# A change to a kernel

A Trainium2 kernel in raw Bass. Each change is traced through the code before it is run; then its result is given, and at the end why.

## The inputs

From the reference program:

~~~python
D_MODEL = 1024
BATCH = 1
SEQ = 512
DEPTH = 1
D_MIX = D_MODEL
ATT_WIDTH = D_MIX // 2
POOL_WIDTH = D_MIX - ATT_WIDTH
HEAD_DIM = 64
N_HEADS = ATT_WIDTH // HEAD_DIM
IDX_HEADS = 4
IDX_DIM = 64
IDX_ROPE_DIM = 32
INDEX_TOPK = 256
POOL_WINDOWS = (2, 4, 8, 16)
N_POOL_GROUPS = len(POOL_WINDOWS)
POOL_CH = POOL_WIDTH // N_POOL_GROUPS
D_FF = 2816
ROPE_THETA = 10000.0
NORM_EPS = 1e-6
Q_BLOCK = 128
IN_SPLITS = (ATT_WIDTH, ATT_WIDTH, ATT_WIDTH, IDX_HEADS * IDX_DIM, IDX_DIM, IDX_HEADS, POOL_WIDTH)
IN_COLS = sum(IN_SPLITS)
GRID_W = 64
CTX_LEN = 256
A_HEADS = 8
A_KV_HEADS = 2
A_GROUPS = A_HEADS // A_KV_HEADS
B_HEADS = 8
B_KV_HEADS = 2
B_GROUPS = B_HEADS // B_KV_HEADS
WINDOW = 128
BLOCK = 128
CONV_WIDTH = 3
LN_EPS = 1e-5
QK_EPS = 1e-6
N_MOD = 6
DEEPNORM_ALPHA = (2.0 * DEPTH) ** 0.25
DEEPNORM_BETA = (8.0 * DEPTH) ** -0.25
OFF_QA = 0
OFF_KA = OFF_QA + A_HEADS * HEAD_DIM
OFF_VA = OFF_KA + A_KV_HEADS * HEAD_DIM
OFF_QB = OFF_VA + A_KV_HEADS * HEAD_DIM
def setup_inputs(seed=0):
    out = dict(first_inputs(seed))
    for name, value in second_inputs(seed + 1).items():
        if name != "x":
            out[name + "_2"] = value
    return out
def setup_inputs(seed=0):
    import zlib
    import numpy as np
    out = dict(_drawn_inputs(seed))
    spreads = {}
    factors = {'ffn1_norm': 4.541,
     'mix_norm': 3.858,
     'q_norm': 8.0,
     'k_norm': 8.0,
     'ffn2_norm': 7.579,
     'ctx_2': 8.0,
     'c_ctx_2': 4.854,
     'b_mod_2': 6.121,
     'b_in_2': 8.0,
     'attn_sink_2': 8.0,
     'q_norm_g_2': 8.0,
     'k_norm_g_2': 8.0,
     'w_branch_a_2': 2.715,
     'w_branch_b_2': 3.194,
     'ln1_b_2': 2.873,
     'conv_b_2': 8.0,
     'ln2_b_2': 2.851}
    for name, (base, spread) in spreads.items():
        noise = np.random.default_rng([zlib.crc32(name.encode()), seed]).standard_normal(out[name].shape)
        drawn = base * np.exp(spread * noise) if base else spread * noise
        out[name] = jnp.asarray(drawn.astype(out[name].dtype))
    for name, factor in factors.items():
        out[name] = (out[name] * factor).astype(out[name].dtype)
    return out
~~~

## The kernel

This version passes the check below. Parts that the changes do not touch are left out, as marked.

~~~python
from contextlib import ExitStack
import numpy as np
import concourse.bass as bass
from concourse import mybir
F32 = mybir.dt.float32
F32R = mybir.dt.float32r
I32 = mybir.dt.int32
ALU = mybir.AluOpType
ACT = mybir.ActivationFunctionType
AX_X = mybir.AxisListType.X
P = 128
D = 1024
S = 512
KT = D // P
ST = S // P
FF = 2816
# ... lines 17 to 22 stand in the diff
NKV = 2
IDX_HEADS, IDX_DIM, IDX_ROT = 4, 64, 32
IDX_COLS = IDX_HEADS * IDX_DIM + IDX_DIM + IDX_HEADS
# ... lines 26 to 29 left out
RMS_EPS, QK_EPS, LN_EPS = 1e-6, 1e-6, 1e-5
IDX_SCALE = (IDX_HEADS ** -0.5) * (IDX_DIM ** -0.5)
ALPHA = 2.0 ** 0.25
NEG = -1e30
# ... lines 34 to 39 stand in the diff
_at = 0
for _name, _w in (("ident", P), ("causal", P), ("band", 7 * P), ("inv_count", 16),
                  ("cos1", ST * DH), ("sin1", ST * DH), ("cosi", ST * IDX_ROT), ("sini", ST * IDX_ROT),
# ... lines 43 to 46 left out
VEC = {"ffn1_norm": (0, 0, 8), "mix_norm": (0, 8, 8), "ffn2_norm": (0, 16, 8), "b_mod": (0, 24, 48),
       "b_gate": (0, 72, 16), "ln1_g": (0, 88, 8), "ln1_b": (0, 96, 8), "ln2_g": (0, 104, 8),
       "ln2_b": (0, 112, 8), "c": (0, 120, 8), "c_ctx": (1, 0, 8), "pool_scale": (1, 8, 4),
       "conv_b": (1, 12, 44), "conv_w0": (2, 0, 44), "conv_w1": (2, 44, 44), "conv_w2": (3, 0, 44)}
def constants():
    out = np.zeros((P, N_CONST), np.float32)
    row, col = np.arange(P)[:, None], np.arange(P)[None, :]
# ... lines 54 to 59 left out
    before = np.where(col >= row, np.float32(0), neg)
    after = np.where(col <= row, np.float32(0), neg)
    zero = np.zeros((P, P), np.float32)
# ... lines 63 to 67 left out
        for where, half in parts:
# ... lines 69 to 79 left out
class Chain:
    def __init__(self, engine, sem):
        self.engine, self.sem, self.n, self.links = engine, sem, 0, 0
    def link(self, instruction):
        instruction.then_inc(self.sem, 1)
        self.n, self.links = self.n + 1, self.links + 1
        self.engine.wait_ge(self.sem, self.n)
    def loop(self, first, end, per, body):
        if first >= end:
            return
        start, links = self.n, self.links
        if end - first == 1:
            body(first)
        else:
            with self.engine.Fori(first, end) as i:
                self.n = start + (i - first) * per
                body(i)
        assert self.links - links == per, (self.links - links, per)
        self.n = start + (end - first) * per
def loop(engine, first, end, body):
    if end - first == 1:
        body(first)
    elif end > first:
        with engine.Fori(first, end) as i:
            body(i)
# ... lines 105 to 108 left out
def _build(nc, t, stack):
    stages = []
    def stage(name, slabs, width, sources):
        base = sum(s["slabs"] for s in stages)
        dmas = len(sources(0, 0))
        raw = sum(s["slabs"] // SLOTS * s["dmas"] for s in stages)
        stages.append(dict(name=name, slabs=slabs, width=width, sources=sources, base=base,
                           dmas=dmas, raw=raw, its=slabs // SLOTS))
# ... lines 117 to 123 stand in the diff
            stage(f"{name}_down{n}", KT, nf * P, lambda i, j, f0=f0, nf=nf: [
                (0, kview(down[f0 * P:(f0 + nf) * P, :])[:, :, bass.ds((i * 4 + j) * P, P)])])
    def columns(name, w, first, n):
        stage(name, n, SLAB, lambda i, j: [(0, kview(w)[:, :, bass.ds((i * 4 + j) * P + first, P)])])
# ... lines 128 to 149 left out
    stage_of = {s["name"]: s for s in stages}
    nxt = {a["name"]: b for a, b in zip(stages, stages[1:])}
    by_act = {"idx", "pool", "q", "k", "v", "gates"}
    drain_base, totals = {}, {"v": KT, "a": 0}
    for s in stages:
        who = "a" if s["name"] in by_act else "v"
        drain_base[s["name"]] = totals[who]
        totals[who] += s["slabs"]
    def sb(name, cols, dt=F32):
        return stack.enter_context(nc.sbuf_tensor(name, [P, cols], dt))
# ... lines 160 to 163 left out
    def at(name, where, cols, dt=F32):
        room, first = where
        base, size = first_byte[room]
# ... lines 167 to 176 left out
    hidH = at("hidH", ("hid", 0), KT * S, F32R)
    hidL = at("hidL", ("hid", KT * S), KT * S, F32R)
    raw = sb("raw", SLOTS * SLAB)
    wH = sb("wH", SLOTS * SLAB, F32R)
    wL = sb("wL", SLOTS * SLAB, F32R)
# ... lines 182 to 186 left out
    zero = sb("zero", 1)
    rB = at("rB", ("stats", 0), S)
    acc = at("acc", ("stats", S), S)
    sq = at("sq", ("stats", 2 * S), S)
    rn = sb("rn", ST)
    small = sb("small", 4 * 64)
    modc = sb("modc", 48)
# ... lines 194 to 207 left out
    pool_head = sb("pool_head", 16)
    inv_w = sb("inv_w", len(POOL_WINDOWS))
    k_scale = sb("k_scale", ST * NH)
    ssq = sb("ssq", 64)
# ... lines 212 to 217 stand in the diff
    ident = cv("ident")
    def col(name, n):
        g, first, _ = VEC[name]
        return cols[:, bass.ds(n + (g * P + first), 1)]
# ... lines 222 to 264 left out
    h3 = at("h3", ("free", 6 * S), S)
    sq2 = at("sq2", ("free", 4 * S), 2 * S)
    dev = at("dev", ("free", 10 * S), 2 * S)
    ln2_gB = at("ln2_gB", ("kv", 0), D)
    ln2_bB = at("ln2_bB", ("kv", D), D)
    out_nat = at("out_nat", ("free", 8 * S), ST * D)
    ps = stack.enter_context(nc.psum_tensor("ps", [P, 8, 512], F32))
    def sem(name):
        return stack.enter_context(nc.semaphore(name))
# ... lines 274 to 280 left out
    lo_ready = sem("lo_ready")
    slab_done = sem("slab_done")
    drained_v, drained_a = sem("drained_v"), sem("drained_a")
# ... lines 284 to 289 left out
    hid_ready = sem("hid_ready")
    sq_ready = sem("sq_ready")
    acc_done = sem("acc_done")
    row_sum, rn_ready, row_bcast = sem("row_sum"), sem("rn_ready"), sem("row_bcast")
# ... lines 294 to 310 left out
    low_zero = sem("low_zero")
    at_T, at_hi, at_lo = sem("at_T"), sem("at_hi"), sem("at_lo")
    gate_ready = sem("gate_ready")
# ... lines 314 to 321 stand in the diff
                w, off = P * (tile + 1), DH * (head % 2)
                yield dict(W=w,
                           products=[(0, [(qT1[off:off + DH, (head // 2) * S + tile * P:][:, 0:P],
# ... lines 325 to 358 left out
    TURN_BANK = [4, 5, 6, 7, 4, 5] + [n % 8 for n in range(K_TURNS, len(TURNS2))]
    ACC_TOTAL = [KT, 2 * KT, 3 * KT, 5 * KT, 6 * KT]
    MOD_FIRST = {("f1", 1): 0, ("f1", 2): 4, ("f2", 0): 7, ("f2", 1): 11}
    ACT_BEFORE = {"f1": 0, "f2": 2 * KT, "f3": 5 * KT}
    SILU_BEFORE = {f"f{a}_up{n}": NF * (a - 1) + f0 for a in (1, 2) for n, (f0, _) in enumerate(PARTS)}
    LN_STEPS = (("x", 0), ("x", 1), ("x", 2), ("x", 3), ("c", 0), ("d", 0), ("d", 1), ("s", 0),
                ("x", 4), ("d", 2), ("s", 1), ("d", 3), ("s", 2), ("x", 5), ("d", 4), ("s", 3), ("d", 5), ("s", 4),
# ... lines 366 to 374 stand in the diff
    V_TURNS = [sum(nb > 1 for nb in blocks_of[:n]) for n in range(len(blocks_of) + 1)]
    GROUPS1, GROUPS2 = len(group1) // NH, len(group2) // NH
    vec_sources = [("ffn1_norm", t["ffn1_norm"][0]), ("mix_norm", t["mix_norm"][0]), ("ffn2_norm", t["ffn2_norm"][0]),
                   ("b_mod", t["b_mod_2"][0]), ("b_gate", t["b_in_2"][0, 1536:]), ("ln1_g", t["ln1_g_2"][0]),
                   ("ln1_b", t["ln1_b_2"][0]), ("ln2_g", t["ln2_g_2"][0]), ("ln2_b", t["ln2_b_2"][0]),
# ... lines 380 to 383 left out
    def tile(buf, n, w=S):
        return buf[:, bass.ds(n * w, w)]
    def bank(b, w=512, first=0):
        return ps[:, b, first:first + w]
    def turned(n):
        what, branch, h, q = TURNS2[n]
        own, other = (lower, upper) if branch == 0 else (upper, lower)
        src = ps[own, TURN_BANK[n], :].rearrange("p (m s) -> p m s", m=2 if what == "c" else 4)
# ... lines 392 to 397 left out
        src = ps[own, TURN_BANK[n], :]
        return src, high[own, h, CTX:], low[own, h, CTX:], high[other, h, CTX:]
    def out_block(n):
        return out_nat[:, (n % ST) * D + (n // ST) * 512:][:, 0:512]
    block = stack.enter_context(nc.Block())
    def rotate(E, link, v, tmp, heads, groups, half, cos, sin, last=None):
# ... lines 404 to 416 left out
        ins = E.tensor_tensor(v, v, tmp, ALU.add)
# ... lines 418 to 424 left out
        link = chain.link
# ... lines 426 to 432 left out
    def _(sp):
        for half in range(2):
# ... lines 435 to 437 left out
        def slab(st, i, j, first=False):
            if not first:
                sp.wait_ge(lo_ready, (i * 4 + (st["base"] + j - 3)) * 2)
            for c, src in st["sources"](i, j):
                k, n = src.shape[1], src.shape[2]
                dst = raw[:, j * SLAB + c * P:j * SLAB + c * P + k * n].rearrange("p (k n) -> p k n", k=k)
                sp.dma_start(dst, src).then_inc(raw_in[j], 16)
        def slabs(st, first, end):
            def body(i):
                for j in range(SLOTS):
                    slab(st, i, j)
            loop(sp, first, end, body)
        for st in stages:
            begun = 0
            if st["name"] == "f1_up0":
# ... lines 453 to 455 left out
                sp.wait_ge(cleared, 1)
                for name, src in vec_sources[1:]:
                    g, first, n = VEC[name]
                    sp.dma_start(vec_rows[first:first + n, g * P:(g + 1) * P],
                                 src.rearrange("(r c) -> r c", c=P)).then_inc(vec_in, 16)
            if st["name"] == "k":
                sp.wait_ge(mod_cols, 7)
                sp.wait_ge(slab_done, stage_of["idx"]["base"])
                sp.dma_start(pool_w[:].rearrange("c (g d) -> c g d", g=4),
                             t["pool_w"][0].rearrange("g c d -> c g d")).then_inc(misc_in, 16)
            if st["name"] == "f2_up2":
                sp.wait_ge(mod_cols, 12)
                sp.dma_start(bias2[:], t["b_in_2"][0:1, 0:1536].broadcast_to([P, 1536])).then_inc(bias_in, 16)
            if st["name"] == "f3_up1":
                sp.wait_ge(slab_done, stage_of["f3_up0"]["base"])
                sp.dma_start(ln2_gB[:], t["ln2_g_2"].broadcast_to([P, D])).then_inc(gb_in, 16)
# ... lines 472 to 482 stand in the diff
    @block.gpsimd
    def _(pool):
        nc.gpsimd.memset(vec_rows[:], 0.0).then_inc(cleared, 1)
        nc.gpsimd.memset(ones[:], 1.0 / D).then_inc(cleared, 1)
        nc.gpsimd.memset(one[:], 1.0).then_inc(cleared, 1)
        nc.gpsimd.memset(zero[:], 0.0).then_inc(cleared, 1)
        for g, w in enumerate(POOL_WINDOWS):
            nc.gpsimd.memset(inv_w[:, g:g + 1], 1.0 / w).then_inc(cleared, 1)
        def lows(st, i, then=None):
            for j in range(SLOTS):
                a, w = j * SLAB, st["width"]
                for n, b in enumerate((a, a + w // 2)):
                    pool.wait_ge(hi_ready, i * 8 + ((st["base"] + j) * 2 + n + 1))
                    nc.gpsimd.tensor_tensor(wL[:, b:b + w // 2], raw[:, b:b + w // 2], wH[:, b:b + w // 2].bitcast(F32),
                                            ALU.subtract).then_inc(lo_ready, 1)
                if then:
                    then(j)
        chain = Chain(pool, p_step)
        link = chain.link
        G = nc.gpsimd
        def pooling(g):
            u, w = tile(u_pool, g), POOL_WINDOWS[g]
            pool.wait_ge(drained_a, drain_base["pool"] + g + 1)
# ... lines 506 to 508 left out
            src, step, bufs = u, 1, [tB, sq]
            while step < w:
# ... lines 511 to 514 left out
                src, step = dst, 2 * step
# ... lines 516 to 520 left out
            G.tensor_copy(u[:, 0:w - 1], head).then_inc(pooled, 1)
            pool.wait_ge(pooled, g + 1)
        for st in stages:
            if st["name"] == "q":
                lows(st, 0, then=pooling)
            elif st["name"] == "out1":
                pool.wait_ge(k_scaled, 1)
                heads_rotated(G, chain, k1, 1, sq, k_scale[:], k_rot)
                loop(pool, 0, st["its"], lambda i, st=st: lows(st, i))
            else:
                if st["name"] == "merge":
                    pool.wait_ge(q2_rot, 1)
                    pool.wait_ge(lo_ready, (st["base"]) * 2)
                    for low, half in ((kLA, upper), (kLB, lower)):
# ... lines 535 to 554 stand in the diff
            return nc.tensor.matmul(out, a, b, start=first, stop=last)
        def split_product(out, wh, wl, xh, xl, first, last):
            product(out, wh, xh, first, False)
            product(out, wh, xl, False, False)
            return product(out, wl, xh, False, last)
        def row_sums(n):
            pe.wait_ge(acc_done, ACC_TOTAL[n])
# ... lines 562 to 564 left out
        def spread_rows(n):
            pe.wait_ge(rn_ready, n + 1)
# ... lines 567 to 569 left out
        def feature_tiles(name, opH, opL, ready, K=KT, drained=drained_v, after=None, late=None, peel=0, during=None, tail=None,
                          first=None):
            st = stage_of[name]
            def body(i):
                for j in range(SLOTS):
                    pe.wait_ge(lo_ready, (i * 4 + (st["base"] + j + 1)) * 2)
                    pe.wait_ge(drained, i * 4 + (drain_base[name] + j - 3))
                    for k in range(K):
                        if j == 0:
                            pe.wait_ge(ready[0], ready[1] + k + 1)
# ... lines 580 to 584 left out
                    mm.then_inc(slab_done, 1)
# ... lines 586 to 599 left out
        def token_tiles(name, width, bank0, before, after=None):
            st = stage_of[name]
            before()
            for j in range(SLOTS):
# ... lines 604 to 612 left out
                mm.then_inc(slab_done, 1)
# ... lines 614 to 622 left out
        for k in range(KT):
# ... lines 624 to 630 left out
            if k == 0:
                pe.wait_ge(gain_in, 16)
                nc.tensor.transpose(bank(7, KT), vec_rows[0:KT, 0:P], ident[0:KT, 0:KT]).then_inc(gain_T, 1)
        def first_slabs():
            for j, k0, k1, then in ((0, 0, 4, None), (1, 0, 4, vector_turns), (0, 4, 8, None), (1, 4, 8, None),
                                    (2, 0, 8, lambda: spread_rows(0)), (3, 0, 8, None)):
                if k0 == 0:
                    pe.wait_ge(lo_ready, (j + 1) * 2)
                for k in range(k0, k1):
                    if j == 0:
                        pe.wait_ge(act_ready, k + 1)
                    a = j * SLAB + k * P
                    mm = split_product(bank(j), wH[:, a:a + P], wL[:, a:a + P],
                                       actH[:, k * S:(k + 1) * S], actL[:, k * S:(k + 1) * S], k == 0, k == KT - 1)
                if k1 == KT:
# ... lines 646 to 653 stand in the diff
                    context_turn()
# ... lines 655 to 660 stand in the diff
        def norm_hook(n):
            def after(i, j):
                if (i, j) == (0, 0):
# ... lines 664 to 693 left out
        st = stage_of["ctxkv"]
# ... lines 695 to 735 left out
        st = stage_of["pool"]
# ... lines 737 to 756 left out
        for n in range(2 * ST):
            src, q = (q1, k1)[n // ST], n % ST
# ... lines 759 to 831 left out
        def turn2(n):
# ... lines 833 to 838 left out
            if what == "q":
                src = [nat[:, q * 1536 + branch * 768 + (4 * h + m) * DH - branch * DH:] for m in range(4)]
            elif what == "k":
                src = [nat[:, m * 1536 + branch * 768 + ATT + h * DH - branch * DH:] for m in range(ST)]
            else:
                src = [kctx[:, (2 * branch + m % 2) * P + (m // 2) * DH - branch * DH:] for m in range(4)]
# ... lines 845 to 848 left out
        def key_turns(j):
            if j == 0:
                pe.wait_ge(drained_v, drain_base["merge"])
# ... lines 852 to 858 left out
        pe.wait_ge(drained_v, drain_base["proj2"])
# ... lines 860 to 866 left out
        for k in range(KT):
            src = attnA if k < 4 else attnB
# ... lines 869 to 871 left out
        def merge(i):
            for j in range(SLOTS):
                pe.wait_ge(lo_ready, (i * 4 + (stage_of["merge"]["base"] + j + 1)) * 2)
                pe.wait_ge(drained_v, i * 4 + (drain_base["merge"] + j - 3))
                for k in range(KT):
                    if j == 0:
                        pe.wait_ge(act_ready, 4 * KT + KT)
                    a = j * SLAB + k * P
                    mm = split_product(bank(j + 4 * (k // 4)), wH[:, a:a + P], wL[:, a:a + P],
                                       actH[:, k * S:(k + 1) * S], actL[:, k * S:(k + 1) * S], k % 4 == 0, k % 4 == 3)
                mm.then_inc(slab_done, 1)
        loop(pe, 0, 2, merge)
# ... lines 884 to 890 stand in the diff
                mm.then_inc(mean_sum, 1)
# ... lines 892 to 899 stand in the diff
            mm.then_inc(row_sum, 1)
        feature_tiles("out2", hidH, hidL, (hid_ready, 2 * (NF + KT) - KT), peel=1, during=provisional_mean(0))
        moments(0)
        pe.wait_ge(rn_ready, 4)
        for q in range(ST):
# ... lines 905 to 924 stand in the diff
        link = chain.link
        act.dma_start(ident, t["const"][:, 0:P]).then_inc(const_in, 16)
# ... lines 927 to 935 left out
        def split(st, i, j):
# ... lines 937 to 940 left out
            if st["name"] != "f1_up0" or not isinstance(i, int):
                act.wait_ge(slab_done, i * 4 + (st["base"] + j - 3))
            for b in (a, a + w // 2):
                nc.scalar.activation(wH[:, b:b + w // 2], raw[:, b:b + w // 2], ACT.Copy).then_inc(hi_ready, 1)
        def slabs(name, per, drain, finish=None):
            st = stage_of[name]
            def body(i, then, k):
                for j in range(SLOTS):
                    drain(i, j)
                    split(then, k, j)
                if finish:
                    finish(i)
            chain.loop(0, st["its"] - 1, per, lambda i: body(i, st, i + 1))
            links = chain.links
            body(st["its"] - 1, nxt.get(name), 0)
            assert chain.links - links == per
        act.wait_ge(gain_T, 1)
        nc.scalar.activation(gain0[:], bank(7, KT), ACT.Copy).then_inc(gain_ready, 1)
# ... lines 959 to 964 left out
        for n in range(2 * ST):
# ... lines 966 to 968 left out
            nc.scalar.activation((sq, rB)[n % 2][:], xnat[:, q * D + half * 512:][:, 0:512], ACT.Square,
                                 accum_out=ssq[:, n:n + 1]).then_inc(sq_ready, 1)
        act.dma_start(const[:, P:], t["const"][:, P:]).then_inc(tables_in, 16)
        for dst, src in ((gain1[:, 0:DH], t["q_norm"]), (gain1[:, DH:], t["k_norm"]),
                         (gain2[:, 0:DH], t["q_norm_g_2"]), (gain2[:, DH:], t["k_norm_g_2"]),
                         (sink[:, 0:NH], t["attn_sink_2"]),
                         (biasx[:, 0:256], t["b_in_2"][:, 512:768]), (biasx[:, 256:512], t["b_in_2"][:, 1280:1536])):
# ... lines 976 to 982 left out
        def nothing(i, j):
# ... lines 984 to 1011 left out
        def token_stage(name, bank0, into, width, wait=None):
# ... lines 1013 to 1019 left out
            for q in range(ST):
                nc.scalar.activation(into[:, q * width:(q + 1) * width], bank(bank0 + q, width), ACT.Copy,
                                     scale=rn[:, q:q + 1]).then_inc(drained_a, 1)
            split(nxt[name], 0, SLOTS - 1)
        def head_squares(src, n):
            act.wait_ge(drained_a, drain_base[("q", "k")[n]] + 4)
            for q in range(ST):
                for head in range(NH):
                    a = head * DH
                    ins = nc.scalar.activation(rel[:, (q % 2) * S + a:][:, 0:DH], src[:, q * ATT + a:][:, 0:DH],
# ... lines 1030 to 1062 left out
        def attention(units, n0, prob, probT):
            def exps(n):
# ... lines 1065 to 1068 left out
                nc.scalar.activation(p, p, ACT.Exp, scale=-1.0, bias=stat[:, c:c + 1],
                                     accum_out=stat[:, 32 + c:33 + c]).then_inc(probs, 1)
# ... lines 1071 to 1094 left out
        def modulated(i, j):
            m = i * 4 + j
            act.wait_ge(drained_v, i * 4 + (drain_base["f2_down2"] + j + 1))
            nc.scalar.activation(tile(actH, m), tile(x, m), ACT.Identity, scale=modc[:, bass.ds(m + 8, 1)],
                                 bias=modc[:, bass.ds(m, 1)]).then_inc(act_hi, 1)
# ... lines 1100 to 1104 left out
        def gate(i, j):
            act.wait_ge(slab_done, i * 4 + (stage_of["gates"]["base"] + j + 1))
            nc.scalar.activation(tile(gates, i * 4 + j), bank(j), ACT.Sigmoid,
                                 bias=col("b_gate", i * 4 + j)).then_inc(drained_a, 1)
        def turned_high(n):
            act.wait_ge(q2_T, max(n, 1) + 1)
            src, high, _, copy = turned(n)
            nc.scalar.activation(high, src, ACT.Copy).then_inc(q2_hi, 1)
            if copy is not None:
                nc.scalar.activation(copy, src, ACT.Copy).then_inc(k2_hi, 1)
# ... lines 1115 to 1123 left out
        for k in range(KT):
            act.wait_ge(at_T, 4 + k + 1)
            nc.scalar.activation(tile(actH, k), bank(k), ACT.Copy).then_inc(at_hi, 1)
        slabs("merge", 0, nothing)
        def ln_squares(n, ks):
# ... lines 1129 to 1135 stand in the diff
        slabs("out2", 0, ln_drain(0))
        ln_squares(0, (7,))
        for k in range(KT):
            act.wait_ge(scaled, k + 1)
            if k >= 2:
                act.wait_ge(act_ready, 5 * KT + k - 1)
            for into, done in ((tile(dev, k % 2), shifted), (tile(actH, k), act_hi)):
                nc.scalar.activation(into, tile(x, k), ACT.Identity, scale=ln_col[:, k:k + 1],
# ... lines 1144 to 1153 stand in the diff
                    gbuf = cg[:, (j // 2) * S:(j // 2 + 1) * S]
                    act.wait_ge(drained_v, i * 4 + (drain_base[name] + j))
                    nc.scalar.activation(gbuf, gbuf, ACT.Silu).then_inc(silu_ready, 1)
# ... lines 1157 to 1170 stand in the diff
        link = chain.link
        V = nc.vector
        def rsqrt(out, v, w, last=None):
            a = small[:, 64:64 + w]
            link(V.tensor_scalar(out.bitcast(I32), v.bitcast(I32), 1, None, ALU.logical_shift_right))
            link(V.tensor_scalar(out.bitcast(I32), out.bitcast(I32), -1.0, RSQRT_MAGIC, ALU.mult, ALU.add))
            for step in range(3):
                link(V.tensor_tensor(a, out, out, ALU.mult))
                link(V.scalar_tensor_tensor(a, a, -0.5, v, ALU.mult, ALU.mult))
                ins = V.scalar_tensor_tensor(out, a, 1.5, out, ALU.add, ALU.mult)
                if step == 2 and last is not None:
                    ins.then_inc(last[0], 1)
                    dve.wait_ge(*last)
                else:
                    link(ins)
# ... lines 1186 to 1194 left out
        def add_term(term, count):
            V.tensor_tensor(acc[:], acc[:], term, ALU.add).then_inc(acc_done, 1)
            dve.wait_ge(acc_done, count)
        for k in range(KT + 1):
            if k < KT:
                dve.wait_ge(xT, k + 1)
                V.tensor_copy(tile(x, k), bank(2 + k % 4)).then_inc(drained_v, 1)
            if k:
                dve.wait_ge(act_hi, k)
                V.scalar_tensor_tensor(tile(actL, k - 1), bank(2 + (k - 1) % 4), gain0[:, k - 1:k],
                                       tile(actH, k - 1).bitcast(F32), ALU.mult, ALU.subtract).then_inc(act_ready, 1)
# ... lines 1206 to 1213 left out
        def mod_products(chunk, half, ctx_too):
            dve.wait_ge(mod_in[half], chunk * 16 + 16)
            n = 2 if ctx_too else 1
            for kk in range(4):
                w = mod_raw[:, (half * 4 + kk) * 512:][:, 0:512]
                for m in range(n):
                    k = half * 4 + kk
                    o, s = mod_acc[:, m * 512:(m + 1) * 512], silu_c[:, m * 8 + k:m * 8 + k + 1]
                    if k == 0:
                        ins = V.tensor_scalar(o, w, s, None, ALU.mult)
                    else:
                        ins = V.scalar_tensor_tensor(o, w, s, o, ALU.mult, ALU.add)
# ... lines 1226 to 1236 left out
        def hidden(name, i, q, hid0):
            st, d0 = stage_of[name], drain_base[name]
# ... lines 1239 to 1249 left out
        def add_down(name):
            st, d0 = stage_of[name], drain_base[name]
# ... lines 1252 to 1258 left out
        def last_down(name, scale, gain, act0, hi0, sq0, acc0):
            st, d0 = stage_of[name], drain_base[name]
# ... lines 1261 to 1298 left out
        for n, (f0, nf) in enumerate(PARTS):
# ... lines 1300 to 1358 left out
        for dst, src in ((qiT[:, 0:S], bank(4)), (qiT[:, S:], bank(5)), (kiT[0:DH, :], ps[0:DH, 6, :]),
                         (kiT[DH:P, :], ps[0:DH, 6, :])):
# ... lines 1361 to 1397 left out
        def attention(units, n0, prob, probT):
            def logits(n):
# ... lines 1400 to 1406 left out
                V.tensor_tensor_reduce(out=prob[:, (n % 3) * 768:][:, 0:u["W"]], in0=src, in1=u["mask"],
                                       scale=-(DH ** -0.5), scalar=start, op0=ALU.add, op1=ALU.min,
                                       accum_out=stat[:, c:c + 1]).then_inc(logit, 1)
# ... lines 1410 to 1421 left out
            def normalise(g):
                u, a = units[g * NH - n0], (g * NH) % 32
                dve.wait_ge(probs, (g + 1) * NH)
                total, inverse = stat[:, 32 + a:32 + a + NH], stat[:, 96 + a:96 + a + NH]
# ... lines 1426 to 1451 left out
        for n, (f0, nf) in enumerate(PARTS):
# ... lines 1453 to 1467 left out
        st, d0 = stage_of["f2_down2"], drain_base["f2_down2"]
# ... lines 1469 to 1510 left out
        for n in range(len(TURNS2)):
            src, high, low, copy = turned(n)
# ... lines 1513 to 1515 left out
            V.tensor_tensor(low, src, high.bitcast(F32), ALU.subtract).then_inc(q2_lo, 1)
        dve.wait_ge(q2_lo, len(TURNS2))
        attention(group2, len(group1), prob2, probT2)
        for k in range(KT):
            dve.wait_ge(at_hi, 4 + k + 1)
            V.tensor_tensor(tile(actL, k), bank(k), tile(actH, k).bitcast(F32), ALU.subtract).then_inc(act_ready, 1)
        def merge(i):
            for j in range(SLOTS):
                m = i * 4 + j
                dve.wait_ge(slab_done, i * 4 + (stage_of["merge"]["base"] + j + 1))
                link(V.tensor_tensor(mA[:], bank(j), tile(gates, m), ALU.mult))
                V.tensor_tensor(mB[:], bank(4 + j), tile(gates, m + 8), ALU.mult).then_inc(drained_v, 1)
                dve.wait_ge(drained_v, i * 4 + (drain_base["merge"] + j + 1))
                link(V.tensor_tensor(mA[:], mA[:], mB[:], ALU.add))
                link(V.tensor_scalar(tile(hidH, m), mA[:], 1.0, None, ALU.mult))
# ... lines 1531 to 1544 stand in the diff
            link(V.memset(acc[:], 0.0))
            for what, k in LN_STEPS:
                if what in "xu":
                    residual_tile(name, k // 4, k % 4, gate0, buf, scale)
                if what in "xa":
                    before += 1
                    add_term(tile(x, k), before)
                if what == "c":
                    dve.wait_ge(mean_sum, n + 1)
                    if n == 0:
                        link(V.memset(sq[:], 0.0))
                    link(V.tensor_scalar(c, ps[:, 5, 8:8 + ST], 2.0, None, ALU.mult))
                    link(V.tensor_scalar(rB[:], bank(4), 2.0, None, ALU.mult))
                if what == "d":
                    if k >= 2:
                        dve.wait_ge(sq_ready, base + k - 1)
                    V.tensor_tensor(tile(dev, k % 2), tile(x, k), rB[:], ALU.subtract).then_inc(centred, 1)
                if what == "s" and n == 0:
                    before += 1
                    dve.wait_ge(sq_ready, base + k + 1)
                    V.tensor_tensor(sq[:], sq[:], tile(sq2, k % 2), ALU.add).then_inc(acc_done, 1)
                    dve.wait_ge(acc_done, before)
            dve.wait_ge(row_sum, 3 + n)
            link(V.tensor_copy(mu, ps[:, 5, 0:ST]))
            link(V.tensor_tensor(md, mu, c, ALU.subtract))
            link(V.tensor_tensor(md, md, md, ALU.mult))
            link(V.scalar_tensor_tensor(small[:, 0:ST], ps[:, 5, 4:4 + ST], LN_EPS, md, ALU.add, ALU.subtract))
            rsqrt(rn[:], small[:, 0:ST], ST)
            V.scalar_tensor_tensor(shift, mu, -1.0, rn[:], ALU.mult, ALU.mult).then_inc(rn_ready, 1)
            dve.wait_ge(rn_ready, 4 + n)
# ... lines 1575 to 1580 stand in the diff
        dve.wait_ge(row_bcast, 4)
        for k in range(KT + 1):
            if k < KT:
                link(V.tensor_tensor(tile(x, k), tile(x, k), bank(7), ALU.subtract))
                V.tensor_tensor(tile(x, k), tile(x, k), bank(6), ALU.mult).then_inc(scaled, 1)
            if k:
                dve.wait_ge(shifted, k)
                dve.wait_ge(act_hi, 4 * KT + k)
                V.tensor_tensor(tile(actL, k - 1), tile(dev, (k - 1) % 2), tile(actH, k - 1).bitcast(F32),
# ... lines 1590 to 1598 stand in the diff
                chan = i * 2 + (f0 + j // 2 + (NF if j % 2 else 0))
                buf = (cg, cu)[j % 2][:, (j // 2) * S:(j // 2 + 1) * S]
                dve.wait_ge(conv_c, i * 4 + (before + j + 1))
                link(V.scalar_tensor_tensor(buf[:, 1:S], bank(j, S - 1), col("conv_w0", chan), buf[:, 1:S],
                                            ALU.mult, ALU.add))
                V.scalar_tensor_tensor(buf[:, 0:S - 1], bank(j, S - 1, 1), col("conv_w2", chan), buf[:, 0:S - 1],
                                       ALU.mult, ALU.add).then_inc(drained_v, 1)
                if j % 2:
                    q = j // 2
                    dve.wait_ge(drained_v, i * 4 + (d + j + 1))
                    dve.wait_ge(silu_ready, i * 2 + (2 * NF + f0 + q + 1))
                    link(V.tensor_tensor(h3[:], cg[:, q * S:(q + 1) * S], buf, ALU.mult))
                    link(V.tensor_scalar(tile(hidH, i * 2 + q), h3[:], 1.0, None, ALU.mult))
# ... lines 1612 to 1629 stand in the diff
          "w_branch_a_2", "w_branch_b_2", "w_out_2", "ln1_g_2", "ln1_b_2", "w_up_2", "conv_w_2", "conv_b_2",
          "w_down_2", "ln2_g_2", "ln2_b_2"]
def kernel(**inputs):
# ... lines 1633 to 1646 left out
~~~

## The check

Each version is built for the chip and then run in the instruction-level simulator with its race detector on. The run must end, and the outputs must be finite and agree with the reference within bounds. A version can fail by a data race, a semaphore race, a deadlock, NaN or inf, wrong values, a read of memory that it has not written, or a refusal by the build. The simulator fills memory that was never written with NaN and refuses most reads of bytes that still belong to an earlier tile.

## Change 1, to the kernel above

~~~diff
--- before.py
+++ after.py
@@ -17,6 +17,7 @@
 NF = FF // P
 CTX = 256
 CT = CTX // P
+HS = S // 2
 DH = 64
 NH = 8
 ATT = NH * DH
@@ -34,6 +35,8 @@
 TAKEN = -3e38
 RSQRT_MAGIC = float(0x5F3759DF)
 PARTS = ((0, 8), (8, 8), (16, 6))
+PARTS3 = ((0, 6), (6, 8), (14, 8))
+PARTS_OF = {"f1": PARTS, "f2": PARTS, "f3": PARTS3}
 SLOTS = 4
 SLAB = 8 * P
 CONST = {}
@@ -117,7 +120,7 @@
     def kview(w):
         return w.rearrange("(k p) n -> p k n", p=P)
     def ffn(name, gate, up, up_off, down):
-        for n, (f0, nf) in enumerate(PARTS):
+        for n, (f0, nf) in enumerate(PARTS_OF[name]):
             stage(f"{name}_up{n}", 2 * nf, SLAB, lambda i, j, f0=f0: [
                 (0, kview(gate if j % 2 == 0 else up)[:, :, bass.ds(
                     (i * 2 + (f0 + j // 2)) * P + (up_off if j % 2 else 0), P)])])
@@ -212,6 +215,7 @@
     stat = sb("stat", 4 * 32)
     ln_col = sb("ln_col", 2 * KT)
     ln_mean = sb("ln_mean", 4 * ST)
+    ln_out = sb("ln_out", 2 * KT)
     def cv(name):
         a, w = CONST[name]
         return const[:, a:a + w]
@@ -314,8 +318,9 @@
     sq_summed = sem("sq_summed")
     mean_sum, centred, scaled, shifted = sem("mean_sum"), sem("centred"), sem("scaled"), sem("shifted")
     conv_c, conv_act = sem("conv_c"), sem("conv_act")
-    fin_T, fin_norm, fin_gained, stored = sem("fin_T"), sem("fin_norm"), sem("fin_gained"), sem("stored")
-    fin_v, fin_p, gb_in = sem("fin_v"), sem("fin_p"), sem("gb_in")
+    fin_T, fin_sum, fin_mean, fin_sq = sem("fin_T"), sem("fin_sum"), sem("fin_mean"), sem("fin_sq")
+    half_done, half_drained = sem("half_done"), sem("half_drained")
+    fin_v, gb_in, stored = sem("fin_v"), sem("gb_in"), sem("stored")
     def units1():
         for tile in reversed(range(ST)):
             for head in range(NH):
@@ -366,9 +371,6 @@
                 ("x", 6), ("d", 6), ("s", 5), ("u", 7), ("d", 7), ("s", 6), ("a", 7), ("s", 7))
     SQUARES_IN_SLAB = ((0, 1), (2, 3), (4, 5), (6,))
     SUMMED = {k: sum(what in "xas" for what, _ in LN_STEPS[:n + 1]) for n, (s_, k) in enumerate(LN_STEPS) if s_ == "s"}
-    BY_POOL = (2, 5)
-    BY_V = tuple(n for n in range(2 * ST) if n not in BY_POOL)
-    FIN_BANK = (4, 6, 7, 0, 1, 2, 3, 5)
     MISC_DMAS = 7
     blocks_of = [u["W"] // P for u in group1 + group2]
     BY_ACT = [max(1, nb // 2) for nb in blocks_of]
@@ -472,11 +474,8 @@
                 sp.dma_start(ln2_bB[:], t["ln2_b_2"].broadcast_to([P, D])).then_inc(gb_in, 16)
             slabs(st, begun, st["its"])
         for n in range(2 * ST):
-            half, q = n // ST, n % ST
-            if n in BY_POOL:
-                sp.wait_ge(fin_p, BY_POOL.index(n) + 1)
-            else:
-                sp.wait_ge(fin_v, BY_V.index(n) + 1)
+            q, half = n // 2, n % 2
+            sp.wait_ge(fin_v, n + 1)
             sp.dma_start(t["out"][0, q * P:(q + 1) * P, half * 512:(half + 1) * 512],
                          out_nat[:, q * D + half * 512:q * D + half * 512 + 512]).then_inc(stored, 16)
         sp.wait_ge(stored, 16 * 2 * ST)
@@ -535,20 +534,6 @@
                         G.memset(low[half, :].bitcast(F32), 0.0).then_inc(low_zero, 1)
                     pool.wait_ge(low_zero, 2)
                 loop(pool, 0, st["its"], lambda i, st=st: lows(st, i))
-        for k in range(KT):
-            pool.wait_ge(sq_ready, 4 * KT + k + 1)
-            if k == 0:
-                pool.wait_ge(rn_ready, 4)
-                G.tensor_copy(sq[:], tile(sq2, 0)).then_inc(sq_summed, 1)
-            else:
-                G.tensor_tensor(sq[:], sq[:], tile(sq2, k % 2), ALU.add).then_inc(sq_summed, 1)
-            pool.wait_ge(sq_summed, k + 1)
-        for n in BY_POOL:
-            o, half = out_block(n), n // ST
-            pool.wait_ge(fin_norm, n + 1)
-            pool.wait_ge(gb_in, 32)
-            link(G.tensor_tensor(o, o, ln2_gB[:, half * 512:half * 512 + 512], ALU.mult))
-            G.tensor_tensor(o, o, ln2_bB[:, half * 512:half * 512 + 512], ALU.add).then_inc(fin_p, 1)
     @block.tensor
     def _(pe):
         def product(out, a, b, first, last):
@@ -646,8 +631,47 @@
                     mm.then_inc(slab_done, 1)
                 if then:
                     then()
+        def natural(n, tiles, ready):
+            half, q = n // ST, n % ST
+            for k in range(4):
+                pe.wait_ge(*ready(k))
+                mm = nc.tensor.transpose(bank(4 + q, P, k * P), x[:, (4 * half + k) * S + q * P:][:, 0:P], ident)
+            mm.then_inc(fin_T, 1)
+        def halves_down(ready, K):
+            st = stage_of["f3_down2"]
+            d0 = drain_base["f3_down2"]
+            for j in range(SLOTS):
+                pe.wait_ge(lo_ready, (st["base"] + j + 1) * 2)
+                pe.wait_ge(drained_v, d0 + j - 3)
+                for k in range(K):
+                    if j == 0:
+                        pe.wait_ge(ready[0], ready[1] + k + 1)
+                    a = j * SLAB + k * P
+                    mm = split_product(bank(j), wH[:, a:a + P], wL[:, a:a + P],
+                                       hidH[:, k * S:(k + 1) * S], hidL[:, k * S:(k + 1) * S], k == 0, k == K - 1)
+                mm.then_inc(slab_done, 1)
+            for half in range(2):
+                for j in range(SLOTS):
+                    if half == 0:
+                        pe.wait_ge(lo_ready, (st["base"] + 4 + j + 1) * 2)
+                        pe.wait_ge(drained_v, d0 + j + 1)
+                    for k in range(K):
+                        a, b = j * SLAB + k * P, k * S + half * HS
+                        mm = split_product(bank(j, HS, half * HS), wH[:, a:a + P], wL[:, a:a + P],
+                                           hidH[:, b:b + HS], hidL[:, b:b + HS], k == 0, k == K - 1)
+                    mm.then_inc(half_done, 1)
+                    if half == 0 and j in (1, 2):
+                        for q in (2 * j - 2, 2 * j - 1):
+                            natural(q, range(4), lambda k: (drained_v, d0 + k + 1))
+                    if half == 1 and j == 1:
+                        for q in range(2):
+                            pe.wait_ge(fin_sq, q + 1)
+                            natural(ST + q, range(4), lambda k: (half_drained, k + 1))
+            for q in range(2, ST):
+                pe.wait_ge(fin_sq, q + 1)
+                natural(ST + q, range(4), lambda k: (half_drained, 4 + k + 1))
         def up_down(name, hid0, first_hook, during=None):
-            for n, (f0, nf) in enumerate(PARTS):
+            for n, (f0, nf) in enumerate(PARTS_OF[name]):
                 hooked = first_hook if n == 0 else None
                 sums = mod_hook(name, n) if (name, n) in MOD_FIRST else None
                 if name == "f1" and n == 2:
@@ -655,6 +679,9 @@
                 feature_tiles(f"{name}_up{n}", actH, actL, (act_ready, ACT_BEFORE[name]), after=hooked,
                               peel=2 if (name, n) == ("f2", 1) else 1 if n == 0 or sums else 0, late=sums,
                               first=first_slabs if (name, n) == ("f1", 0) else None)
+                if (name, n) == ("f3", 2):
+                    halves_down((hid_ready, hid0 + f0), nf)
+                    continue
                 feature_tiles(f"{name}_down{n}", hidH, hidL, (hid_ready, hid0 + f0), K=nf,
                               after=(lambda i, j, nf=nf, sums=sums: (i, j) == (0, 1) and sums(nf // 2 - 1)) if sums else None,
                               during=during if n == 2 else None, peel=1 if sums or during and n == 2 else 0)
@@ -884,7 +911,7 @@
         def provisional_mean(n):
             def during():
                 pe.wait_ge(acc_done, ACC_TOTAL[2 + n] + 4)
-                pe.wait_ge(drained_v, drain_base[("out2", "f3_down2")[n]])
+                pe.wait_ge(drained_v, drain_base["out2"])
                 product(bank(4), ones[:], acc[:], True, True)
                 for q in range(ST):
                     mm = product(ps[:, 5, 8 + q:9 + q], acc[:, q * P:(q + 1) * P], ones[:, 0:1], True, True)
@@ -892,8 +919,6 @@
             return during
         def moments(n):
             pe.wait_ge(acc_done, ACC_TOTAL[3 + n])
-            if n == 1:
-                pe.wait_ge(sq_summed, KT)
             for q in range(ST):
                 product(ps[:, 5, q:q + 1], acc[:, q * P:(q + 1) * P], ones[:, 0:1], True, True)
                 mm = product(ps[:, 5, 4 + q:5 + q], sq[:, q * P:(q + 1) * P], ones[:, 0:1], True, True)
@@ -905,20 +930,7 @@
             product(bank(6, P, q * P), rn[:, q:q + 1].broadcast_to([P, P]), ident, True, True)
             mm = product(bank(7, P, q * P), ln_mean[:, q:q + 1].broadcast_to([P, P]), ident, True, True)
         mm.then_inc(row_bcast, 1)
-        up_down("f3", 2 * (NF + KT), None, during=provisional_mean(1))
-        for n in range(2 * ST):
-            half, q = n // ST, n % ST
-            if n == 0:
-                pe.wait_ge(centred, KT + 1)
-                pe.wait_ge(drained_v, drain_base["f3_down2"] + 5)
-            if n == ST:
-                moments(1)
-                pe.wait_ge(drained_v, drain_base["f3_down2"] + KT)
-            if n == 2 * ST - 1:
-                pe.wait_ge(rn_ready, 5)
-            for k in range(4):
-                mm = nc.tensor.transpose(bank(FIN_BANK[n], P, k * P), x[:, (4 * half + k) * S + q * P:][:, 0:P], ident)
-            mm.then_inc(fin_T, 1)
+        up_down("f3", 2 * (NF + KT), None)
     @block.scalar
     def _(act):
         chain = Chain(act, a_step)
@@ -1129,7 +1141,7 @@
             for k in ks:
                 act.wait_ge(centred, n * KT + k + 1)
                 if k >= 2:
-                    act.wait_ge(*((acc_done, ACC_TOTAL[2] + SUMMED[k - 2]) if n == 0 else (sq_summed, k - 1)))
+                    act.wait_ge(acc_done, ACC_TOTAL[2] + SUMMED[k - 2])
                 nc.scalar.activation(tile(sq2, k % 2), tile(dev, k % 2), ACT.Square).then_inc(sq_ready, 1)
         def ln_drain(n):
             return lambda i, j: ln_squares(n, SQUARES_IN_SLAB[j]) if i == 1 else None
@@ -1144,10 +1156,10 @@
                                      bias=ln_col[:, KT + k:KT + k + 1]).then_inc(done, 1)
         def conv(name, n0):
             def drain(i, j):
-                chan = i * 2 + (PARTS[n0][0] + j // 2 + (NF if j % 2 else 0))
+                chan = i * 2 + (PARTS3[n0][0] + j // 2 + (NF if j % 2 else 0))
                 buf = (cg, cu)[j % 2][:, (j // 2) * S:(j // 2 + 1) * S]
                 act.wait_ge(slab_done, i * 4 + (stage_of[name]["base"] + j + 1))
-                act.wait_ge(hid_ready, i * 2 + (2 * (NF + KT) + PARTS[n0][0] + j // 2 - 1))
+                act.wait_ge(hid_ready, i * 2 + (2 * (NF + KT) + PARTS3[n0][0] + j // 2 - 1))
                 nc.scalar.activation(buf, bank(j), ACT.Identity, scale=col("conv_w1", chan),
                                      bias=col("conv_b", chan)).then_inc(conv_c, 1)
                 if j % 2:
@@ -1157,14 +1169,16 @@
             return drain
         for n in range(len(PARTS)):
             slabs(f"f3_up{n}", 0, conv(f"f3_up{n}", n))
-            slabs(f"f3_down{n}", 0, nothing if n < 2 else ln_drain(1))
-        ln_squares(1, (7,))
-        act.wait_ge(rn_ready, 5)
+            slabs(f"f3_down{n}", 0, nothing)
+        for q in range(ST):
+            act.wait_ge(fin_T, q + 1)
+            nc.scalar.activation(out_block(q), bank(4 + q), ACT.Copy, accum_out=ssq[:, q:q + 1]).then_inc(fin_sum, 1)
+        act.wait_ge(fin_mean, 1)
         for n in range(2 * ST):
             q = n % ST
             act.wait_ge(fin_T, n + 1)
-            nc.scalar.activation(out_block(n), bank(FIN_BANK[n]), ACT.Identity, scale=rn[:, q:q + 1],
-                                 bias=ln_mean[:, 3 * ST + q:3 * ST + q + 1]).then_inc(fin_norm, 1)
+            nc.scalar.activation(tile(sq2, n % 2), bank(4 + q), ACT.Square, scale=D ** -0.5, bias=ssq[:, 8 + q:9 + q],
+                                 accum_out=ssq[:, 32 + n:33 + n]).then_inc(fin_sq, 1)
     @block.vector
     def _(dve):
         chain = Chain(dve, v_step)
@@ -1531,14 +1545,20 @@
                 V.tensor_tensor(tile(hidL, m), mA[:], tile(hidH, m).bitcast(F32), ALU.subtract).then_inc(hid_ready, 1)
                 dve.wait_ge(hid_ready, i * 4 + (2 * NF + KT + j + 1))
         chain.loop(0, 2, 12, merge)
+        def gated_tile(name, i, j, gate0):
+            m = i * 4 + j
+            dve.wait_ge(slab_done, i * 4 + (stage_of[name]["base"] + j + 1))
+            V.scalar_tensor_tensor(tile(x, m), bank(j), modc[:, bass.ds(m + gate0, 1)], tile(x, m),
+                                   ALU.mult, ALU.add).then_inc(drained_v, 1)
         def residual_tile(name, i, j, gate0, buf, scale):
             m = i * 4 + j
             dve.wait_ge(slab_done, i * 4 + (stage_of[name]["base"] + j + 1))
             V.tensor_scalar(buf[:], bank(j), modc[:, bass.ds(m + gate0, 1)], None, ALU.mult).then_inc(drained_v, 1)
             dve.wait_ge(drained_v, i * 4 + (drain_base[name] + j + 1))
             link(V.scalar_tensor_tensor(tile(x, m), tile(x, m), scale, buf[:], ALU.mult, ALU.add))
-        def residual(name, gate0, buf, scale):
-            chain.loop(0, 2, 4, lambda i: [residual_tile(name, i, j, gate0, buf, scale) for j in range(SLOTS)])
+        def residual(name, gate0):
+            chain.loop(0, 2, 0, lambda i: [gated_tile(name, i, j, gate0) for j in range(SLOTS)])
+            dve.wait_ge(drained_v, drain_base[name] + KT)
         def residual_norm(n, name, gate0, buf, scale):
             before, base = ACC_TOTAL[2 + n], 3 * KT + n * KT
             mu, c, md, shift = (ln_mean[:, g * ST:(g + 1) * ST] for g in range(4))
@@ -1575,6 +1595,8 @@
         residual_norm(0, "out2", 16, mA, ALPHA)
         s2 = modc[:, 32:40]
         g0, b0 = (cols[:, VEC[n][1]:VEC[n][1] + KT] for n in ("ln1_g", "ln1_b"))
+        link(V.tensor_scalar(ln_out[:, 0:KT], g0, ALPHA, None, ALU.mult))
+        link(V.tensor_scalar(ln_out[:, KT:], b0, ALPHA, None, ALU.mult))
         link(V.tensor_tensor(ln_col[:, 0:KT], g0, s2, ALU.mult))
         link(V.tensor_tensor(ln_col[:, KT:], b0, s2, ALU.mult))
         link(V.tensor_tensor(ln_col[:, KT:], ln_col[:, KT:], modc[:, 24:32], ALU.add))
@@ -1590,9 +1612,9 @@
                                 ALU.subtract).then_inc(act_ready, 1)
         dve.wait_ge(scaled, KT)
         for k in range(KT):
-            link(V.tensor_scalar(tile(x, k), tile(x, k), col("ln1_g", k), col("ln1_b", k), ALU.mult, ALU.add))
+            link(V.tensor_scalar(tile(x, k), tile(x, k), ln_out[:, k:k + 1], ln_out[:, KT + k:KT + k + 1], ALU.mult, ALU.add))
         def conv(i, n):
-            name, (f0, nf) = f"f3_up{n}", PARTS[n]
+            name, (f0, nf) = f"f3_up{n}", PARTS3[n]
             s, d = stage_of[name], drain_base[name]
             before = 2 * f0
             for j in range(SLOTS):
@@ -1612,18 +1634,70 @@
                     V.tensor_tensor(tile(hidL, i * 2 + q), h3[:], tile(hidH, i * 2 + q).bitcast(F32),
                                     ALU.subtract).then_inc(hid_ready, 1)
                     dve.wait_ge(hid_ready, i * 2 + (2 * (NF + KT) + f0 + q + 1))
-        for n, (f0, nf) in enumerate(PARTS):
+        for n, (f0, nf) in enumerate(PARTS3):
             chain.loop(0, nf // 2, 8, lambda i, n=n: conv(i, n))
             if n < 2:
-                residual(f"f3_down{n}", 40, h3, ALPHA if n == 0 else 1.0)
-            else:
-                residual_norm(1, "f3_down2", 40, h3, 1.0)
+                residual(f"f3_down{n}", 40)
+        for j in range(SLOTS):
+            gated_tile("f3_down2", 0, j, 40)
+        def half_tile(half, j):
+            m = 4 + j
+            part = x[:, m * S + half * HS:][:, 0:HS]
+            dve.wait_ge(half_done, half * 4 + j + 1)
+            V.scalar_tensor_tensor(part, bank(j, HS, half * HS), modc[:, 40 + m:41 + m], part,
+                                   ALU.mult, ALU.add).then_inc(half_drained, 1)
+        total, c_bias, c_half, c_neg = ssq[:, 0:ST], ssq[:, 8:8 + ST], ssq[:, 12:12 + ST], ssq[:, 16:16 + ST]
+        rest, md, m2, mu_neg = ssq[:, 20:20 + ST], ssq[:, 24:24 + ST], ssq[:, 28:28 + ST], ssq[:, 40:40 + ST]
+        squares, var = (ssq[:, 32:32 + ST], ssq[:, 36:36 + ST]), small[:, 0:ST]
+        def final_mean(q0):
+            for q in (q0, q0 + 1):
+                dve.wait_ge(fin_T, ST + q + 1)
+                ins = V.tensor_tensor_reduce(out=dev[:, (q % 2) * S:][:, 0:S], in0=bank(4 + q),
+                                             in1=zero[:, 0:1].broadcast_to([P, S]), scale=1.0, scalar=0.0,
+                                             op0=ALU.add, op1=ALU.add, accum_out=rest[:, q:q + 1])
+            link(ins)
+            two = slice(q0, q0 + 2)
+            link(V.scalar_tensor_tensor(md[:, two], rest[:, two], 1.0 / D, c_half[:, two], ALU.mult, ALU.add))
+            link(V.tensor_tensor(mu_neg[:, two], c_neg[:, two], md[:, two], ALU.subtract))
+        def gained_block(q, half):
+            o, src = out_block(half * ST + q), bank(4 + q) if half else out_block(q)
+            V.scalar_tensor_tensor(o, src, mu_neg[:, q:q + 1], ln2_gB[:, half * 512:half * 512 + 512], ALU.add, ALU.mult)
+        def final_rn(q0):
+            two = slice(q0, q0 + 2)
+            link(V.tensor_tensor(m2[:, two], md[:, two], md[:, two], ALU.mult))
+            dve.wait_ge(fin_sq, ST + q0 + 2)
+            link(V.scalar_tensor_tensor(var[:, two], squares[0][:, two], LN_EPS, squares[1][:, two], ALU.add, ALU.add))
+            link(V.tensor_tensor(var[:, two], var[:, two], m2[:, two], ALU.subtract))
+            rsqrt(rn[:, two], var[:, two], 2)
+        def last_block(q, half):
+            o = out_block(half * ST + q)
+            V.scalar_tensor_tensor(o, o, rn[:, q:q + 1], ln2_bB[:, half * 512:half * 512 + 512],
+                                   ALU.mult, ALU.add).then_inc(fin_v, 1)
+        for j in range(SLOTS):
+            half_tile(0, j)
+        dve.wait_ge(fin_sum, ST)
+        link(V.tensor_scalar(c_neg, total, -2.0 / D, None, ALU.mult))
+        link(V.tensor_scalar(c_half, total, -1.0 / D, None, ALU.mult))
+        V.tensor_scalar(c_bias, total, -2.0 * D ** -1.5, None, ALU.mult).then_inc(fin_mean, 1)
+        half_tile(1, 0)
+        half_tile(1, 1)
         dve.wait_ge(gb_in, 32)
-        for n in BY_V:
-            o, half = out_block(n), n // ST
-            dve.wait_ge(fin_norm, n + 1)
-            link(V.tensor_tensor(o, o, ln2_gB[:, half * 512:half * 512 + 512], ALU.mult))
-            V.tensor_tensor(o, o, ln2_bB[:, half * 512:half * 512 + 512], ALU.add).then_inc(fin_v, 1)
+        final_mean(0)
+        for half in range(2):
+            gained_block(0, half)
+        final_rn(0)
+        half_tile(1, 2)
+        for half in range(2):
+            last_block(0, half)
+        half_tile(1, 3)
+        final_mean(2)
+        for q in range(1, ST):
+            for half in range(2):
+                gained_block(q, half)
+        final_rn(2)
+        for q in range(1, ST):
+            for half in range(2):
+                last_block(q, half)
 _NAMES = ["x", "ffn1_norm", "ffn1_w_gate", "ffn1_w_up", "ffn1_w_down", "mix_norm", "w_in", "q_norm", "k_norm",
           "pool_w", "pool_scale", "w_out", "ffn2_norm", "ffn2_w_gate", "ffn2_w_up", "ffn2_w_down", "c_2", "ctx_2",
           "c_ctx_2", "w_mod_2", "b_mod_2", "w_in_2", "b_in_2", "attn_sink_2", "q_norm_g_2", "k_norm_g_2",
~~~

### Trace

1. Diff hunks in order.
 - Constants: HS = 256; PARTS3 = (0,6),(6,8),(14,8) for f3, through PARTS_OF.
 - ffn stages use PARTS_OF.
 - New SBUF ln_out (16 columns).
 - Semaphores fin_norm, fin_gained and fin_p go; fin_sum, fin_mean, fin_sq, half_done and half_drained come.
 - BY_POOL, BY_V and FIN_BANK go.
 - SP stores follow fin_v in q-major order.
 - GpSimd loses its sq sums and final blocks.
 - PE gains natural and halves_down (banks 0-3 in column halves, banks 4-7 for transposes) and loses the old final loop.
 - ACT: the conv offset uses PARTS3; the tail copies banks 4-7 into out_block and squares into sq2 with accumulators in ssq.
 - DVE: gated_tile, a pre-scaled ln_out, half_tile, and the final_mean, gained_block, final_rn and last_block functions, using ssq, small, rn, dev and out_nat.

2. Does PARTS3 break counts? The groups sum to 6+8+8 = 22 = NF. Each nf is even and at most KT, so hid has room. f3_down0 gets width 6*P from `nf * P`, and PE takes K=6. ACT waits hid_ready at 2*(NF+KT)+f0+j//2-1, and DVE's conv produces 2*(NF+KT)+f0+q+1. SILU_BEFORE covers only f1 and f2. The three users agree.

3. ALPHA folding: ln_out holds g0*ALPHA and b0*ALPHA, both linked before use. The gated_tile adds bank*gate to x without a scale. The old code multiplied x by ALPHA on the first down stage only, so the algebra matches. Each gated tile touches its own x tile; `residual` waits drained_v at drain_base+KT before the next stage rewrites it.

4. Slab flow in halves_down. The first four slabs increment slab_done to base+4. ACT's `split(st, 1, j)` waits 4+(base+j-3) = base+j+1, met for j = 0..3. The second four do not increment slab_done, and the last stage has no successor: `nxt.get(name)` is None. The wait lo_ready at (base+4+j+1)*2 is the normal pair count for slabs 4 to 7. No wait here lacks its increment.

5. Do the transposes deadlock? After half 0 j=1, natural(0) and natural(1) wait drained_v up to d0+4, fed by the four gated tiles. After j=2, natural(2) and natural(3) follow. ACT then copies banks 4-7 (fin_sum 1..4), and DVE's fin_mean follows four half_tile(0,·), which need half_done 1..4, all from PE before half 1. ACT squares give fin_sq 1..4. In half 1 after j=1, natural(4) waits fin_sq 1 and half_drained 4. natural(6) and natural(7) wait half_drained 8, which needs half_tile(1,3). Before that, DVE needs fin_T 6 for final_mean(0) and fin_sq 6 for final_rn(0). Both follow natural(5). The chain is acyclic.

6. Statistics. total is the sum over features 0-511 and c = 2*total/D. The square's bias -2*D**-1.5*total with scale D**-0.5 gives (x-c)²/D. md = (rest-total)/D is mean-c; mu_neg = -c-md = -mean; var = sum + eps - md². (x-mean)*g, then *rn + b, is the layer norm. The formulas hold if their inputs do.

7. PSUM sharing. half 1 writes `bank(j, HS, half * HS)`, columns 256-511 of bank j, and PE has no wait on half_drained before j=0 of half 1, while half_tile(0,j) reads columns 0-255. Likewise DVE's final_mean and ACT's Square both read bank 4+q, each released by fin_T alone. The Trainium skill (PSUM page) states that two engines on one bank and quadrant collide even at disjoint columns, reads against reads included. The bytes do not conflict, since columns are disjoint or both sides read. Whether the check counts bank-level overlap as a race is not shown. `start` on half 1 clears bits and not data, so half 0 sums survive. This stays a possible B.

8. Where does final_mean write? `out=dev[:, (q % 2) * S:][:, 0:S]`. The allocations are `dev = at("dev", ("free", 10 * S), 2 * S)` and `out_nat = at("out_nat", ("free", 8 * S), ST * D)`. In the room "free", out_nat covers 8S to 8S+4096 = 16S, and dev covers 10S to 12S, inside it. out_block(n) starts at (n%4)*1024 + (n//4)*512:
 - out_block(0): free 8S to 9S.
 - out_block(4): 9S to 10S.
 - out_block(1): 10S to 11S, which is dev[:, 0:S].
 - out_block(5): 11S to 12S, which is dev[:, S:2S].
 Question: is out_block(1) live when dev is written?

9. Trip through it. ACT runs `activation(out_block(q), bank(4 + q), ACT.Copy, ...)` for q = 0..3, so out_block(1) holds the first 512 features of token tile 1. DVE passes `dve.wait_ge(fin_sum, ST)` first, so the copy is complete. Then final_mean(0) with q=0 writes 512 columns of tile 0's second half into dev[:, 0:S], i.e. over out_block(1). With q=1 it writes out_block(5), not yet live. final_mean(2) with q=2 writes dev[:, 0:S] again, with tile 2's second half. Only after that does `gained_block(1, 0)` read `src = out_block(q)`, out_block(1), with mu_neg of tile 1. Nothing rewrites it in between: ACT's Square writes sq2 (free 4S to 6S), and bank 5 by then holds the second half. Thus output rows 128-255, columns 0-511 are built from tile 2's second-half features.

10. Could this be a race or unwritten read instead? The ACT write is ordered before the DVE writes by fin_sum, and the later DVE read follows linked instructions on the same engine. The bytes are written and finite. The overlay names share the room by design, as h3, dev and out_nat already do. So the data there is finite but wrong, though last written through `dev` and read through `out_nat`. In the old code dev was dead once rn_ready reached 5, before any out_nat write; that order is now reversed.

11. Remaining places. out_block(5) receives scratch at q=3 and is then overwritten by gained_block(1,1) from bank 5. SP's order q=n//2, half=n%2 matches last_block's order of fin_v. ssq slices 0-4, 8-20, 20-32, 32-40 and 40-44 are disjoint within 64. GpSimd touches no PSUM.

12. Weighing: the overwrite of out_block(1) occurs on every schedule and spoils an eighth of the output with unrelated normalised features, far beyond rounding. The bank sharing of step 7 is the rival, if bank-level conflicts are reported. The forecast is a finished run with wrong values.

Verdict before the run: it gives wrong values (chance of passing: 4 in 100).

### Result

The version failed with a data race.

~~~text
PsumBankConflict: PSUM bank conflict (core 0): PE WRITE(ps) and the earlier DVE READ(ps) both use PSUM bank 0, partitions 0-31, and nothing orders them: the earlier instruction is DVE instruction #1484 and engine PE is only synchronized with DVE instructions through #1483.
Prior Instruction I-17056 : DVE TensorScalarPtr wait:S[half_done]>=1 out=[dt.float32@x_set+2048:[[4096, 128], [1, 256]]] in=[dt.float32@ps_set:[[4096, 128], [1, 256]], dt.float32@modc_set+44:[[48, 128], [1, 1]], dt.float32@x_set+2048:[[4096, 128], [1, 256]]] op0=AluOpType.mult reverse0=False op1=AluOpType.add reverse1=False apply_transpose=False is_tensor_scalar_addr=False is_scalar_tensor_tensor=True is_tensor_tensor_scan=False negate_second_output=False  update:S[half_drained]++1
Current Instruction I-10246 :  PE Matmult out=[dt.float32@ps_set+256:[[4096, 128], [1, 256]]] in=[dt.float32r@hidH_51_set+256:[[4096, 128], [1, 256]], dt.float32r@wH_set:[[4096, 128], [1, 128]]] start_tensor_calc=True stop_tensor_calc=False tile_size=(128, 128) tile_position=(0, 0) 
~~~

## Trying a fix

Steps 7 and 9. Step 7's half 1 is the message: PE's Matmult writes `ps_set+256`, bank 0, without waiting for DVE #1484, `half_tile(0, 0)`. A repair needs `half_drained` on PE, `fin_sq` before DVE's bank reads, and scratch away from step 9's `out_block(1)`.

~~~diff
--- before.py
+++ after.py
@@ -656,4 +656,6 @@
                         pe.wait_ge(lo_ready, (st["base"] + 4 + j + 1) * 2)
                         pe.wait_ge(drained_v, d0 + j + 1)
+                    else:
+                        pe.wait_ge(half_drained, j + 1)
                     for k in range(K):
                         a, b = j * SLAB + k * P, k * S + half * HS
@@ -1652,6 +1654,6 @@
         def final_mean(q0):
             for q in (q0, q0 + 1):
-                dve.wait_ge(fin_T, ST + q + 1)
-                ins = V.tensor_tensor_reduce(out=dev[:, (q % 2) * S:][:, 0:S], in0=bank(4 + q),
+                dve.wait_ge(fin_sq, ST + q + 1)
+                ins = V.tensor_tensor_reduce(out=(rB, acc)[q % 2][:], in0=bank(4 + q),
                                              in1=zero[:, 0:1].broadcast_to([P, S]), scale=1.0, scalar=0.0,
                                              op0=ALU.add, op1=ALU.add, accum_out=rest[:, q:q + 1])
~~~

PE now writes half 1 of bank j only after `half_tile(0, j)`. DVE reads bank 4+q after ACT's second square of it, and its scratch goes to `rB` and `acc`, which nothing in the new tail reads. The waits add no cycle: `half_drained` 1 to 4 needs only half 0, and `fin_sq` 5 and 6 need only `natural(4)` and `natural(5)`. The main risks are an ordering fault in left-out lines and an unlinked pair on one engine. Chance of passing: 82 in 100.

The patched version failed with a data race.

~~~text
RaceCondition: Single-core race (core 0)
WRITE(sq2_110) without proper synchronization with prior op WRITE(sq2_110) which is Activation instruction #1197, but this WRITE is only synchronized with Activation instructions through #1196.
Prior Instruction I-13067 : ACT Activation wait:S[fin_T]>=1 out=[dt.float32@sq2_110_set:[[1024, 128], [1, 512]], dt.float32@ssq_set+32:[[64, 128], [1, 1]]] in=[dt.float32@ps_set+2048:[[4096, 128], [1, 512]], dt.float32@ssq_set+8:[[64, 128], [1, 1]], 0.03125, 0] func=ActivationFunctionType.Square  update:S[fin_sq]++1
Current Instruction I-13071 : ACT Activation wait:S[fin_T]>=3 out=[dt.float32@sq2_110_set:[[1024, 128], [1, 512]], dt.float32@ssq_set+34:[[64, 128], [1, 1]]] in=[dt.float32@ps_set+3072:[[4096, 128], [1, 512]], dt.float32@ssq_set+10:[[64, 128], [1, 1]], 0.03125, 0] func=ActivationFunctionType.Square  update:S[fin_sq]++1
~~~

### A second try, on top of the first

The first fault is gone: the bank 0 message no longer appears, and a race that it hid now shows. Both numbered instructions are ACT's. Activation #1197 is the tail's Square with `ssq+32`, n = 0, and the current one has `ssq+34`, n = 2. Both write `tile(sq2, 0)`, since n % 2 repeats. Before n = 2 the loop waits only for `fin_T` 3, which PE raised in half 0, before any square, and `fin_mean` 1 reaches only the copies, so ACT is known finished through #1196. Change 1's tail loop brought this in; `ln_squares` keeps a wait from k = 2 on. The repair has to order square n behind square n-2. `fin_sq` already counts the squares, so n-1 is the count, and the same wait serves every reuse up to n = 7.

~~~diff
--- before.py
+++ after.py
@@ -1180,4 +1180,6 @@
             q = n % ST
             act.wait_ge(fin_T, n + 1)
+            if n >= 2:
+                act.wait_ge(fin_sq, n - 1)
             nc.scalar.activation(tile(sq2, n % 2), bank(4 + q), ACT.Square, scale=D ** -0.5, bias=ssq[:, 8 + q:9 + q],
                                  accum_out=ssq[:, 32 + n:33 + n]).then_inc(fin_sq, 1)
~~~

Count n-1 means that square n-2 has finished, so each rewrite of a `sq2` half is ordered. The wait asks only for squares already issued on the same engine, so it cannot deadlock. On DVE, `rB`, `acc` and the blocks updated in place have a linked instruction between one use and the next. What remains is a fault later in the tail that this race hid, or wrong values from a place not printed. Chance of passing: 85 in 100.

The patched version passed the check.

The run confirms that the patched version passes; it was not run on a chip. The bank message vanished with the `half_drained` wait and the `sq2` race with the `fin_sq` wait, so the patch removes both reported faults. The two are not alike: the `half_drained` wait orders a write behind a read whose data the output needs, while the `fin_sq` wait in ACT's loop orders two writes of scratch that nothing in the tail reads. The printed tail uses only the accumulators of these squares, in separate columns of `ssq`, so this last wait changes no result and serves the check. Moving scratch to `rB` and `acc` and the `fin_sq` wait in `final_mean` were never tested alone. That the bytes of `rB` and `acc` are free in the tail rests partly on the layout of the rooms, whose lines are left out. `final_mean` gives up its overlap with ACT's square of the same bank, and the `fin_sq` wait in `final_rn` is now redundant.

## Why change 1 failed

The deciding rule is per bank: the Trainium skill's PSUM page says two engines on one bank and quadrant collide even at disjoint columns. Before the change each `f3_down2` slab filled a whole bank behind a `drained_v` wait, and ACT alone read the final transposes.

On a chip an overlap raises `PSUM_COLLISION` and damages data. Three slabs of half 0 lie between, so the overlap need not occur on every run, but nothing excludes it (not run).

The second fault follows the check's rule that ACT's own earlier write must be known finished before its bytes are written again; program order is not enough. The old `ln_squares` had `sq_summed` for this.

The trace in hindsight. Step 7 found the exact pair, then set it aside: "Whether the check counts bank-level overlap as a race is not shown." The text of the check indeed does not say so, but the result does: the `PsumBankConflict` is counted as a data race. Step 12 then ranked the missing order below the overwrite, as a rival only "if bank-level conflicts are reported", whereas a detector that looks for missing order objects whatever the timing. It also stops at the access, before any output is compared, so step 12's forecast of a finished run was false.

The overwrite in steps 8 and 9 recounts correctly, but its effect was not run; the patched version lacks it, since `final_mean` writes `rB` and `acc`. Step 7's second conflict, DVE and ACT both reading bank 4+q, is also real by the page, and no run showed it; the patched version orders those reads.

The trace looked at reuse of `dev` but not at ACT's own reuse of `sq2`, where the change dropped the waits between squares.

To carry over. When a change splits a PSUM bank into column halves, check that the write of the second half is ordered after the other engine's read of the first half, by a wait of its own or through a chain of waits. Disjoint columns do not excuse it, because the rule is per bank and quadrant. When a loop on ACT alternates two scratch buffers, check also that each reuse is ordered after the earlier write's completion, even on that one engine, since the check asks for it.
